# A change to a kernel

A Trainium2 kernel in raw Bass. Each change is traced through the code before it is run; then its result is given, and at the end why.

## The inputs

From the reference program:

~~~python
D_MODEL = 1024
BATCH = 1
SEQ = 256
DEPTH = 1
CHUNK = 64
D_MIX = D_MODEL
D_SSM = D_MIX // 2
SSM_GROUP = 16
N_SSM_GROUPS = D_SSM // SSM_GROUP
SSM_STATE = 64
D_ATT = D_MIX - D_SSM
HEAD_DIM = 64
N_HEADS = D_ATT // HEAD_DIM
Q_BLOCK = 128
N_EXPERTS = 64
TOP_K = 8
N_EXPERT_GROUPS = 8
TOPK_GROUPS = 4
D_EXPERT = 256
D_SHARED = 256
ROUTED_SCALE = 2.5
TOKEN_BLOCK = 128
EPS = 1e-6
DT_MIN = 1e-3
DT_MAX = 1e-1
LAMBDA_RE_MAX = -1e-4
kernel_name = "hymba_s5_stickbreak_moe_block"
_drawn_inputs = setup_inputs
def setup_inputs(seed: int = 0) -> dict:
    key = jax.random.key(seed)
    ks = jax.random.split(key, 32)
    f32 = jnp.float32
    L, G, P, H = DEPTH, N_SSM_GROUPS, SSM_STATE, SSM_GROUP
    nrm = lambda k, shape, s: jax.random.normal(k, shape, f32) * s
    gain = lambda k, shape: 1.0 + 0.01 * jax.random.normal(k, shape, f32)
    d_in = D_SSM + 3 * D_ATT
    return {
        "x": jax.random.normal(ks[0], (BATCH, SEQ, D_MODEL), f32),
        "g_mix": gain(ks[1], (L, D_MODEL)),
        "w_in": nrm(ks[2], (L, D_MODEL, d_in), D_MODEL ** -0.5),
        "lam_re": -0.5 + 0.01 * jax.random.normal(ks[3], (L, G, P), f32),
        "lam_im": jnp.pi * jnp.arange(P, dtype=f32)[None, None, :]
                  + 0.01 * jax.random.normal(ks[4], (L, G, P), f32),
        "b_re": nrm(ks[5], (L, G, P, H), (2.0 * H) ** -0.5),
        "b_im": nrm(ks[6], (L, G, P, H), (2.0 * H) ** -0.5),
        "c_re": nrm(ks[7], (L, G, H, P), (2.0 * P) ** -0.5),
        "c_im": nrm(ks[8], (L, G, H, P), (2.0 * P) ** -0.5),
        "d_skip": jax.random.normal(ks[9], (L, D_SSM), f32),
        "log_step": jax.random.uniform(ks[10], (L, G), f32, math.log(DT_MIN), math.log(DT_MAX)),
        "w_glu": nrm(ks[11], (L, D_SSM, D_SSM), D_SSM ** -0.5),
        "b_glu": nrm(ks[12], (L, D_SSM), 0.01),
        "g_q": gain(ks[13], (L, HEAD_DIM)),
        "g_k": gain(ks[14], (L, HEAD_DIM)),
        "g_out_ssm": gain(ks[15], (L, D_SSM)),
        "g_out_att": gain(ks[16], (L, D_ATT)),
        "w_out": nrm(ks[17], (L, D_MIX, D_MODEL), D_MIX ** -0.5),
        "g_ffn": gain(ks[18], (L, D_MODEL)),
        "w_router": nrm(ks[19], (L, D_MODEL, N_EXPERTS), D_MODEL ** -0.5),
        "router_bias": nrm(ks[20], (L, N_EXPERTS), 0.01),
        "e_w1": nrm(ks[21], (L, N_EXPERTS, D_MODEL, D_EXPERT), D_MODEL ** -0.5),
        "e_w3": nrm(ks[22], (L, N_EXPERTS, D_MODEL, D_EXPERT), D_MODEL ** -0.5),
        "e_w2": nrm(ks[23], (L, N_EXPERTS, D_EXPERT, D_MODEL), D_EXPERT ** -0.5),
        "s_w1": nrm(ks[24], (L, D_MODEL, D_SHARED), D_MODEL ** -0.5),
        "s_w3": nrm(ks[25], (L, D_MODEL, D_SHARED), D_MODEL ** -0.5),
        "s_w2": nrm(ks[26], (L, D_SHARED, D_MODEL), D_SHARED ** -0.5),
    }
def setup_inputs(seed=0):
    import zlib
    import numpy as np
    out = dict(_drawn_inputs(seed))
    spreads = {}
    factors = {}
    for name, (base, spread) in spreads.items():
        noise = np.random.default_rng([zlib.crc32(name.encode()), seed]).standard_normal(out[name].shape)
        drawn = base * np.exp(spread * noise) if base else spread * noise
        out[name] = __import__('jax').numpy.asarray(drawn.astype(out[name].dtype))
    for name, factor in factors.items():
        out[name] = (out[name] * factor).astype(out[name].dtype)
    return out
~~~

## The kernel

This version passes the check below. Parts that the changes do not touch are left out, as marked.

~~~python
from contextlib import ExitStack
import numpy as np
import concourse.bass as bass
from concourse import mybir
FP32 = mybir.dt.float32
BF16 = mybir.dt.bfloat16
I32 = mybir.dt.int32
ALU = mybir.AluOpType
ACT = mybir.ActivationFunctionType
AX = mybir.AxisListType
D = 1024
T = 256
DS = 512
KT = D // 128
G, P, H = 32, 64, 16
PR = G // 2
L = 8
C = T // L
NH, DH = 8, 64
E, TOPK, NG, GE, TOPG = 64, 8, 8, 8, 4
F = 256
SLOTS = 32
EB = 4
NB = E // EB
NPAIR = EB // 2
N_FIXED = 8
N_WIDE = 4
N_SMALL = 24
N_PLAIN = E - N_FIXED - N_WIDE - N_SMALL
MAX_EXTRA = 88
assert MAX_EXTRA % EB == 0 and MAX_EXTRA >= 2 * (T // 2 * TOPK // (SLOTS + 1)) + N_SMALL
PLAIN_AT = 2 * N_WIDE
EXTRA_AT = PLAIN_AT + N_PLAIN
SMALL_AT = EXTRA_AT + MAX_EXTRA
RANKED = SMALL_AT + N_SMALL
COLS = N_FIXED + RANKED
N_AHEAD = 4
FIRST_PLAIN = (N_FIXED + PLAIN_AT) // EB + N_AHEAD
N_NORMAL = FIRST_PLAIN + N_PLAIN // EB
N_LAST = N_SMALL // EB - N_AHEAD
FIRST_BATCHES = ("plain", "plain", "small", "small", "wide", "small", "small", "wide") + ("plain",) * 5
N_FIRST = len(FIRST_BATCHES)
# ... lines 43 to 51 left out
def times(rooms, s):
    return sum(s in r for r in rooms)
LOADS_BEHIND = N_FIRST - 1 - min([times(AT13, s) for s in HOME13] + [times(AT2, s) for s in HOME2])
MAX_FULL = MAX_EXTRA // EB
EPS = 1e-6
ROUTED_SCALE = 2.5
BIG = 3.0e38
TWO_PI = 2 * np.pi
PI_DOWN = 3.1415925
ROUND_MAGIC = 12582912.0
RSQRT_MAGIC = 1597463007.0
def two_pi_parts():
    parts, rest = [], TWO_PI
    for bits in (10, 10, 24):
        scale = 2.0 ** (bits - 1 - np.floor(np.log2(abs(rest))))
        part = float(np.round(rest * scale) / scale)
        parts.append(float(np.float32(part)))
        rest -= parts[-1]
    return parts
def build(nc, I, out):
    ctx = ExitStack()
    with ctx:
        def sb(name, words, dt=FP32, parts=128):
            return ctx.enter_context(nc.sbuf_tensor(name, [parts, words], dt))
        def sem(name):
            return ctx.enter_context(nc.semaphore(name))
        SLOT_W = 3 * 2048
# ... lines 79 to 88 left out
        ps = [ctx.enter_context(nc.psum_tensor(f"bank{i}", [128, 512], FP32)) for i in range(8)]
        GAINS = 2 * KT + 14
# ... lines 91 to 93 left out
        def piece(region, words, size):
            at = taken.get(words, 0)
            taken[words] = at + size
            assert at + size <= region.shape[1], (words, at + size)
            return region[:, at:at + size]
# ... lines 99 to 106 left out
        U = piece(ring, "s5", G * C)
        UV = U.rearrange("p (g c) -> p g c", g=G)
# ... lines 109 to 113 left out
        PW = [par(9 * PR).rearrange("p (k r) -> p k r", k=9) for _ in range(2)]
# ... lines 115 to 156 left out
        PG = rx(2 * EB * SLOTS).rearrange("p (a e s) -> p a e s", a=2, e=EB)
        PT = reg_d[:, 2048:2304].rearrange("p (a t) -> p a t", a=2)
# ... lines 159 to 175 left out
        def weights13(li, s):
            return slot13[s], w13_in[s], li * 16 + 16
        def weights2(li, s):
            return slot2[s], w2_in[s], li * 16 + 16
        def rooms_of(before, loads, table, home, end=None):
            if end is not None:
                again = set(sum(table is AT13 and END13[:end] or table is AT2 and END2[:end] or (), ()))
                return [loads + (times(table, s) + LOADS_BEHIND - N_FIRST + 1) if s in home else times(table, s) + (s in again)
                        for s in (END13 if table is AT13 else END2)[end]], (END13 if table is AT13 else END2)[end]
            it = 0 if before is None else before + 1
            if isinstance(it, int) and it < N_FIRST:
                slots = table[it] if len(table[it]) == EB else [table[it][i // 2] for i in range(EB)]
                return [times(table[:it], s) for s in slots], slots
            return [loads + (times(table, s) + LOADS_BEHIND - N_FIRST + 1) for s in home], home
# ... lines 190 to 243 left out
        step_ready a_ready th_ready exps_ready u_done u_evac U_ready qk_done qk_evac qk_normed
        v_done v_evac gq_ready qkT_done qkT_act
        Et_ready Bbar_ready G_ready E_done E_act K_done K_evac diag_ready T_zero T_dma V_done V_act VT_done S_ready
        z_done zc_ready e_ready ln_ready sp_ready L_ready zi_done w_ready wm_ready pv_done pv_act
# ... lines 248 to 253 left out
        S = {n: sem(n) for n in names}
        w13_in = [sem(f"w13_in{s}") for s in range(len(room13))]
        w2_in = [sem(f"w2_in{s}") for s in range(len(room2))]
        def chunked(ap):
            return ap.rearrange("p (c q a) -> p a q c", q=4, a=2)
        def y_bank(a):
            return 2 + 2 * a
# ... lines 261 to 288 left out
            def load13(s, e):
                sp.dma_start(room13[s], w13v[bass.ds(e, 1)].rearrange("o p w -> (o p) w")).then_inc(w13_in[s], 16)
            def load2(s, e):
                sp.dma_start(room2[s], w2v[bass.ds(e, 1)].rearrange("o p w -> (o p) w")).then_inc(w2_in[s], 16)
            def load_batch(experts_of, before):
                for p in range(NPAIR):
                    sp.wait_ge(S["up_done"], before * NPAIR + (p + 1))
                    for e in (2 * p, 2 * p + 1):
                        load13(HOME13[e], experts_of[e])
                sp.wait_ge(S["down_done"], before * 2 + 2)
                for e in range(EB):
                    load2(HOME2[e], experts_of[e])
# ... lines 301 to 328 left out
            def expert(at):
                return sp.value_load(experts[0:1, bass.ds(at, 1)], min_val=0, max_val=E - 1)
            def listed(at, step=1):
                return [expert(at + step * s) for s in range(EB)]
# ... lines 333 to 530 left out
        def _(pool):
            n = [0]
            def step(ins):
                n[0] += 1
                ins.then_inc(S["pool_chain"], 1)
                pool.wait_ge(S["pool_chain"], n[0])
# ... lines 537 to 549 left out
            def causal(buf, done):
                d = buf.rearrange("p (b t) -> p b t", b=3)[:, 0::2, :]
                nc.gpsimd.affine_select(out=d, in_=d, compare_op=ALU.is_gt, fill=0.0, base=0,
                                        pattern=[[0, 2], [1, 128]], channel_multiplier=-1).then_inc(S[done], 1)
# ... lines 554 to 568 left out
            def count_up(t, pattern, base):
                return nc.gpsimd.iota(t, pattern=pattern, base=base, channel_multiplier=0,
                                      allow_small_or_imprecise_dtypes=True)
# ... lines 572 to 580 left out
            nc.gpsimd.iota(e_col, pattern=[[0, 1]], base=0, channel_multiplier=1,
                           allow_small_or_imprecise_dtypes=True).then_inc(S["rx_ready"], 1)
        @block.tensor
        def _(pe):
            def mm(out_, lhsT, rhs, start=True, stop=True, **kw):
                return nc.tensor.matmul(out_, lhsT, rhs, start=start, stop=stop, **kw)
            for a in range(2):
                for k in range(KT):
# ... lines 589 to 594 left out
            def project_qk(n, halves):
                pe.wait_ge(S[("", "wq_in", "wk_in")[n]], 16)
                for a in halves:
                    for k in range(KT):
                        last = mm(ps[1 + n + 2 * a][:, :], hnT[:, k, 128 * a:128 * a + 128], w_in[:, n, k, :], k == 0, k == KT - 1)
                    last.then_inc(S["qk_done"], 1)
            def project_v(a, ks=range(KT)):
                for k in ks:
                    last = mm(ps[6 + a][:, :], hnT[:, k, 128 * a:128 * a + 128], w_in[:, 3, k, :], k == 0, k == KT - 1)
                if k == KT - 1:
                    last.then_inc(S["v_done"], 1)
            pe.wait_ge(S["xT_ready"], KT)
            project_qk(1, (0, 1))
            pe.wait_ge(S["ident_ready"], 1)
            pe.wait_ge(S["Et_ready"], 1)
            pe.wait_ge(S["u_evac"], 2)
            for n in range(8):
                if n >= 4:
                    pe.wait_ge(S["E_act"], n - 3)
                for m in range(4):
                    r, i = (4 * n + m) // 2, m % 2
                    last = nc.tensor.transpose(ps[(0, 1, 6, 7)[n % 4]][:, 128 * m:128 * m + 128],
                                               Et[i][:, 128 * r:128 * r + 128], ident[:, :])
                last.then_inc(S["E_done"], 1)
            project_qk(2, (0,))
            pe.wait_ge(S["E_act"], 8)
            pe.wait_ge(S["U_ready"], 1)
            for b in range(2):
                for i in range(4 * b, 4 * b + 4):
                    o = ps[b].rearrange("p (r i s) -> p r i s", r=2, i=2)[:, (i // 2) % 2, :, 64 * (i % 2):64 * (i % 2) + 64]
                    for q in range(4):
                        last = mm(o[32 * q:32 * q + 32], UV[:, 8 * q + i, :],
                                  EmV[:, 4 * q + i // 2, :, 64 * (i % 2):64 * (i % 2) + 64])
                last.then_inc(S["V_done"], 1)
            project_qk(2, (1,))
            pe.wait_ge(S["V_act"], 2)
            for i in range(2):
                for r in range(4):
                    last = nc.tensor.transpose(ps[i][:, 128 * r:128 * r + 128], Vs[:, 256 * r + 128 * i:256 * r + 128 * i + 128], ident[:, :])
                last.then_inc(S["VT_done"], 1)
            pe.wait_ge(S["Bbar_ready"], 1)
            pe.wait_ge(S["G_ready"], 1)
            pe.wait_ge(S["qk_evac"], 2)
            for n in range(4):
                for i in range(2):
                    for m in range(4):
                        for half in range(2):
                            rows = slice(64 * half, 64 * half + 64)
                            last = mm(ps[2 + 2 * half][32 * m:32 * m + H, 128 * n:128 * n + 128], Bbar[i][rows, 4 * n + m, :],
                                      GmV[i][rows, 4 * n + m, 0:8, :], i == 0, i == 1)
            last.then_inc(S["K_done"], 2)
            pe.wait_ge(S["wv_in"], 16)
            project_v(0)
            pe.wait_ge(S["qk_normed"], 2)
            pe.wait_ge(S["K_evac"], 8)
            for n in (0, 2, 1, 3):
                for m in range(2):
                    for a in range(2):
                        c0 = 512 * (n // 2) + 128 * (2 * (n % 2) + m)
                        last = nc.tensor.transpose(ps[2 + n][:, 256 * m + 128 * a:256 * m + 128 * a + 128],
                                                   qk[:, a, c0:c0 + 128], ident[:, :])
                last.then_inc(S["qkT_done"], 1)
            def scores_of_pair(m):
                if m >= 2:
                    pe.wait_ge(S["w_ready"], 2 * m - 2)
                for a in range(2):
                    for i in range(2):
                        rows, z = slice(64 * i, 64 * i + 64), ps[2 + (2 * m + i) % 4]
                        if a == 0:
                            mm(z[:, 0:256], kT[rows, m, 0:128], qT[rows, m, :], True, False, skip_group_check=True)
                        else:
                            mm(z[:, 256:384], kT[rows, m, 128:256], qT[rows, m, 128:256], False, False,
                               skip_group_check=True).then_inc(S["z_done"], 1)
            def add_logs(h):
                z, Lm = ps[2 + h % 4], attL[h % 2]
                pe.wait_ge(S["L_ready"], h + 1)
                mm(z[:, 0:256], negtri[:, :], Lm[:, 0:256], False, False, skip_group_check=True)
                mm(z[:, 128:256], negones[:, :], Lm[:, 256:384], False, False, skip_group_check=True)
                mm(z[:, 256:384], negtri[:, :], Lm[:, 256:384], False, True, skip_group_check=True).then_inc(S["zi_done"], 1)
            def values_of_pair(m):
                o = ps[6 + m % 2]
                if m == 0:
                    pe.wait_ge(S["v_evac"], 2)
                if m >= 2:
                    pe.wait_ge(S["pv_act"], m - 1)
                pe.wait_ge(S["wm_ready"], 2 * m + 2)
                for a in range(2):
                    for i in range(2):
                        h, rows = 2 * m + i, slice(64 * i, 64 * i + 64)
                        if a == 0:
                            mm(o[rows, 0:256], v[:, 0, DH * h:DH * h + DH], attW[h % 4][:, 0:256], True, False, skip_group_check=True)
                        else:
                            mm(o[rows, 128:256], v[:, 1, DH * h:DH * h + DH], attW[h % 4][:, 256:384], False, True,
                               skip_group_check=True).then_inc(S["pv_done"], 1)
            Sr, Si = (scan_t[n].rearrange("p (r c) -> p r c", r=PR) for n in (4, 5))
            def s5_output_pair(n):
                if n == 0:
                    pe.wait_ge(S["S_ready"], 1)
                    pe.wait_ge(S["T_dma"], L * 16)
                tile = lambda q, i: ps[i][32 * q:32 * q + 32, 128 * n:128 * n + 128]
                for w, st in enumerate((Sr, Si)):
                    for q in range(4):
                        r = 4 * q + n
                        for i in range(2):
                            rows = slice(64 * i, 64 * i + 64)
                            mm(tile(q, i), st[rows, r, :], GmV[w][rows, r, 1:9, :], w == 0, False)
                for i in range(2):
                    for q in range(4):
                        g = 8 * q + 2 * n + i
                        last = mm(tile(q, i), UV[:, g, :], TmV[:, g, :], False, True)
                    if n == 3:
                        last.then_inc(S["y5_done"], 1)
            pe.wait_ge(S["qkT_act"], 4)
            scores_of_pair(0)
            scores_of_pair(1)
            project_v(1, range(0, 4))
            pe.wait_ge(S["ones_ready"], 1)
            pe.wait_ge(S["negtri_ready"], 1)
            for m in range(NH // 2):
                add_logs(2 * m)
                if m == 1:
                    project_v(1, range(4, KT))
                if m >= 2:
                    s5_output_pair(m - 2)
                add_logs(2 * m + 1)
                if m >= 1:
                    values_of_pair(m - 1)
                if m < 2:
                    scores_of_pair(m + 2)
            s5_output_pair(2)
            values_of_pair(3)
            s5_output_pair(3)
            def sums_of_squares(sq, col, m):
                for a in range(2):
                    last = mm(ps[7][:, col + a:col + a + 1], sq[:, m, 128 * a:128 * a + 128], ones_col, m == 0 and a == 0, m == 3 and a == 1,
                              skip_group_check=True)
                if m == 3:
                    last.then_inc(S["sso_done"], 1)
            pe.wait_ge(S["pv_act"], 4)
            pe.wait_ge(S["wo_in"], 16)
            def project_attention(a):
                for hf in range(2):
                    for k in range(4):
                        last = mm(ps[2 + 2 * a + hf][:, :], mixT[:, 4 + k, 128 * a:128 * a + 128],
                                  w_out[:, 4 + k, 512 * hf:512 * hf + 512], k == 0, k == 3)
                        if a == 0 and hf == 0:
                            sums_of_squares(sqa, 2, k)
                    last.then_inc(S["opa_done"], 1)
            project_attention(0)
            pe.wait_ge(S["y5_gelu"], 2)
            for a in range(2):
                for q in range(4):
                    j = 2 * q + a
                    last = nc.tensor.transpose(ps[a][:, 128 * q:128 * q + 128], ygel[:, 128 * j:128 * j + 128], ident[:, :])
                last.then_inc(S["yT_done"], 1)
            pe.wait_ge(S["glu_in"], 16)
            pe.wait_ge(S["yT_act"], 1)
            pe.wait_ge(S["yT_dve"], 1)
            for m in range(4):
                for k in range(4):
                    last = mm(ps[m // 2][:, 256 * (m % 2):256 * (m % 2) + 256], w_glu[:, k, 128 * m:128 * m + 128],
                              mixT[:, k, :], k == 0, k == 3)
                last.then_inc(S["zg_done"], 1)
# ... lines 758 to 760 left out
            def project_state(a, hf):
                n = (0, 1, 7, 6)[2 * a + hf]
                if n == 7:
                    pe.wait_ge(S["sso_evac"], 1)
                for k in range(4):
                    last = mm(ps[n][:, :], mixT[:, k, 128 * a:128 * a + 128],
                              w_out[:, k, 512 * hf:512 * hf + 512], k == 0, k == 3)
                    if a == 0 and hf == 0:
                        sums_of_squares(sqs, 0, k)
                last.then_inc(S["ops_done"], 1)
            def turn_h(a):
                pe.wait_ge(S["h_ready"], a + 1)
                av = acc[:, D * a:D * a + D].rearrange("p (m k) -> p k m", k=KT)
                for k in range(KT):
                    last = nc.tensor.transpose(ps[2 + 2 * a + k // 4][:, 128 * (k % 4):128 * (k % 4) + 128], av[:, k, :], ident[:, :])
                last.then_inc(S["hT_done"], 1)
            def router_logits(a):
                pe.wait_ge(S["hT_act"], a + 1)
                pe.wait_ge(S["hT_dve"], a + 1)
                for k in range(KT):
                    last = mm(ps[7][:, E * a:E * a + E], hT[:, k, 128 * a:128 * a + 128], w_rt[:, k, :], k == 0, k == KT - 1)
                last.then_inc(S["lg_done"], 1)
            def shared_up(a, ks):
                for k in ks:
                    last = mm(ps[a][:, :], hT[:, k, 128 * a:128 * a + 128], sh13[:, k, :], k == 0, k == KT - 1)
                if k == KT - 1:
                    last.then_inc(S["sh_up"], 1)
                elif a == 1 and k in (3, 5):
                    last.then_inc(S["sh_part"], 1)
# ... lines 790 to 817 left out
            pe.wait_ge(S["slots_ready"], 1)
            for w, t in enumerate((pos[:, 0, 0:E], pos[:, 1, 0:E], gate[:, 0, 0:E], gate[:, 1, 0:E])):
                last = nc.tensor.transpose(ps[7][0:E, 128 * w:128 * w + 128], t, ident[:, :])
            nc.tensor.transpose(ps[2][0:E, 0:128], tot, ident[:, :]).then_inc(S["pgT_done"], 1)
            shared_up(0, range(7, KT))
            shared_up(1, range(6, KT))
            def count_extras():
                pe.wait_ge(S["cnt_done"], 1)
                mm(ps[5][0:E, 508:509], tri_b[0:E, 0:E], more_b[0:E, :])
                mm(ps[5][:, 509:510], ones_b[0:E, :], more_b[0:E, :]).then_inc(S["first_done"], 1)
            def list_items():
                pe.wait_ge(S["selx_ready"], 1)
                pe.wait_ge(S["pgT_evac"], 1)
                pe.wait_ge(S["rx_ready"], 1)
                for a in range(2):
                    mm(ps[4][:, RANKED * a:RANKED * a + RANKED], pgT[:, a, :], selx[0:E, :], True, False)
                    mm(ps[4][:, RANKED * a:RANKED * a + RANKED], ones_b[0:E, :], offs[0:E, :], False, True)
                    mm(ps[5][:, RANKED * a:RANKED * a + RANKED], pgT[:, 2 + a, :], selx[0:E, :])
                mm(ps[4][:, 2 * RANKED:2 * RANKED + N_SMALL], pgT[:, 4, :], selx[0:E, SMALL_AT:RANKED])
                mm(ps[5][0:1, 2 * RANKED:3 * RANKED], e_col[0:E, :], selx[0:E, :]).then_inc(S["extra_done"], 1)
            def gather_first(n):
                for k in (2 * n, 2 * n + 1):
                    o = ps[6 + n % 2][:, 256 * (k % 2):256 * (k % 2) + 256].rearrange("p (e a s) -> p a e s", e=EB, a=2)
                    for a in range(2):
                        last = mm(o[:, a], hs[:, a, k, :], P0[:, a])
                last.then_inc(S["gath_done"], 1)
# ... lines 844 to 863 left out
            for a in range(2):
                pe.wait_ge(S["sh_act"], a + 1)
                av = act_o[a].rearrange("p (m j) -> p j m", j=2)
                for j in range(2):
                    last = nc.tensor.transpose(ps[2 + a][:, 128 * j:128 * j + 128], av[:, j, :], ident[:, :])
                last.then_inc(S["sh_T"], 1)
            def up(it, p, before, kind, loads=None):
# ... lines 871 to 906 left out
            def turn(it, p, by=1):
                pe.wait_ge(S["act_ready"], it * NPAIR + (p + 1))
                av = act_o[p].rearrange("p (m j) -> p j m", j=2)
                for j in range(2):
                    last = nc.tensor.transpose(ps[p][:, 128 * j:128 * j + 128], av[:, j, :], ident[:, :])
                last.then_inc(S["t_done"], by)
            def down(it, a, before, kind, loads=None, end=None):
                li, slots = rooms_of(before, loads, AT2, HOME2, end)
                w2, arrived, landed = zip(*(weights2(li[i], slots[i]) for i in range(EB)))
                if a == 0:
                    pe.wait_ge(S["actT_ready"], it * NPAIR + NPAIR)
                    for e in range(EB):
                        pe.wait_ge(arrived[e], landed[e])
                for hf in range(2):
                    for j in range(2):
                        for e in range(EB):
                            if kind == "small":
                                t = actT[0][:, j, 32 * e:32 * e + 32]
                            else:
                                c0 = 64 * (e % 2) + SLOTS * a
                                t = actT[e // 2][:, j, c0:c0 + SLOTS]
                            last = mm(ps[y_bank(a) + hf][32 * e:32 * e + 32, :], t,
                                      w2[e][:, hf, j, :], j == 0, j == 1)
                last.then_inc(S["down_done"], 2 if kind == "small" else 1)
            def turn_slots(it, kind):
                pe.wait_ge(S["PG_ready"], it + 1)
                for a in range(2):
                    nc.tensor.transpose(ps[6 + a][:, 0:128], PG[:, a], ident[:, :]).then_inc(S["gt_done"], 1)
            def combine(it, kind, shared=False):
                for a in range(2):
                    pe.wait_ge(S["y_act"], it * 2 + (a + 1))
                    pe.wait_ge(S["y_dve"], it * 2 + (a + 1))
                    for hf in range(2):
                        bank = ps[y_bank(a) + hf]
                        if shared:
                            pe.wait_ge(S["sh_actT"], 2)
                            for j in range(2):
                                mm(bank[:, :], actT_s[a][:, j, :], sh2[:, j, 512 * hf:512 * hf + 512], j == 0, False)
                        mm(bank[:, :], PT[:, a, :], y_s[:, 0 if kind == "small" else a, 512 * hf:512 * hf + 512],
                           not shared, True).then_inc(S["comb_mm"], 1)
            def down_and_combine_last(it):
                w2 = [w.rearrange("p (f j n) -> p f j n", f=2, j=2) for w in last2]
                pe.wait_ge(S["actT_ready"], it * NPAIR + NPAIR)
                for hf in range(2):
                    pe.wait_ge(S["last_hi" if hf else "last_in"], 16 * EB)
                    for j in range(2):
                        for e in range(EB):
                            last = mm(ps[y_bank(0) + hf][32 * e:32 * e + 32, :], actT[0][:, j, 32 * e:32 * e + 32],
                                      w2[e][:, hf, j, :], j == 0, j == 1)
                    last.then_inc(S["down_done"], 1)
                for hf in range(2):
                    pe.wait_ge(S["y_act"], it * 2 + (hf + 1))
                    for a in range(2):
                        mm(ps[y_bank(a) + hf][:, :], PT[:, a, :], y_s[:, 0, 512 * hf:512 * hf + 512]).then_inc(S["comb_mm"], 1)
            def batch(before, kind="plain", was="plain", then="plain", shared=False, loads=None, end=None):
                it = 0 if before is None else before + 1
                small = then == "small"
                pe.wait_ge(S["xa"], it * 2 + 2)
                pe.wait_ge(S["xd"], it * 2 + 2)
                if kind == "small":
                    combine(before, was, shared)
                    turn_slots(it, kind)
                    up_all(it, before, loads, end)
                else:
                    up(it, 0, before, kind, loads)
                    if before is None:
                        list_items()
                    else:
                        combine(before, was, shared)
                    turn_slots(it, kind)
                    up(it, 1, before, kind, loads)
                turn(it, 0, 2 if kind == "small" else 1)
                pe.wait_ge(S["gm_act"], it + 1)
                pe.wait_ge(S["gm_dve"], it + 1)
                if then is not None:
                    pe.wait_ge(S["P_ready"], it + 2)
                    if before is None:
                        pe.wait_ge(S["parts_ready"], 1)
                    gather_slices(0, small)
                    gather_slices(1, small)
                if kind != "small":
                    turn(it, 1)
                if then is not None:
                    pe.wait_ge(S["xa"], it * 2 + 3)
                    gather_slices(2, small)
                    pe.wait_ge(S["xd"], it * 2 + 3)
                    gather_slices(3, small)
                if then is None:
                    pe.wait_ge(S["acc_added"], before * 4 + 4)
                    down_and_combine_last(it)
                    return
                for a in range(1 if kind == "small" else 2):
                    if before is None and a == 1:
                        pe.wait_ge(S["route_ready"], 1)
                    elif before is not None:
                        pe.wait_ge(S["acc_added"], before * 4 + (2 * a + 2))
                    down(it, a, before, kind, loads, end)
            count_extras()
            batch(None)
            for it in range(1, N_FIRST):
                batch(it - 1, FIRST_BATCHES[it], FIRST_BATCHES[it - 1],
# ... lines 1008 to 1017 left out
        def _(act):
            def copy(out_, in_, scale=1.0):
                return nc.scalar.activation(out_, in_, ACT.Copy, scale=scale)
            act.dma_start(dT[0:H, :], I["d_skip"]).then_inc(S["d_in"], 16)
            act.wait_ge(S["params_in"], 16)
            nc.scalar.activation(ls, ls, ACT.Exp).then_inc(S["step_ready"], 1)
            act.wait_ge(S["a_ready"], 1)
            nc.scalar.activation(mag, mag, ACT.Exp)
            nc.scalar.activation(rho, rho, ACT.Exp)
            act.wait_ge(S["xT_in"], 16)
            for k in range(1, KT, 2):
                copy(hnC[:, k, :], xT[:, k, :], scale=g_mix[:, k:k + 1]).then_inc(S["xC_odd"], 1)
            act.wait_ge(S["th_ready"], 1)
            nc.scalar.activation(sinv, th, ACT.Sin)
            nc.scalar.activation(cosv, th, ACT.Sin, scale=0.5).then_inc(S["exps_ready"], 1)
            for i, (arrived, rows, square) in enumerate((("x_in", acc, reg_b), ("nat_in", x_nat, x_nat))):
                act.wait_ge(S[arrived], 16)
                for a in range(2):
                    nc.scalar.activation(square[:, D * a:D * a + D], rows[:, D * a:D * a + D], ACT.Square,
                                         accum_out=ssx[:, 2 * i + a:2 * i + a + 1]).then_inc(S["ssx_ready"], 1)
            uvv = uev.rearrange("p (g a h) -> p a g h", g=G, a=2)
            act.wait_ge(S["rsx_ready"], 1)
            def evac_u(a):
                act.wait_ge(S["u_done"], a + 1)
                copy(uvv[:, a], ps[a][:, :].rearrange("p (g h) -> p g h", g=G), scale=rsx[:, a:a + 1]).then_inc(S["u_evac"], 1)
            evac_u(0)
            evac_u(1)
            def evac_qk(n):
                for a in range(2):
                    bank = ps[2 + n + 2 * a]
                    act.wait_ge(S["qk_done"], 2 * n + a + 1)
                    nc.scalar.activation(sqtmp[:, 1024 * a + 512 * n:1024 * a + 512 * n + 512], bank[:, :], ACT.Square, scale=rs_nat[:, a:a + 1])
                    copy(qk[:, a, 512 * n:512 * n + 512], bank[:, :], scale=rs_nat[:, a:a + 1]).then_inc(S["qk_evac"], 1)
            def evac_v(a):
                act.wait_ge(S["v_done"], a + 1)
                copy(v[:, a, :], ps[6 + a][:, :], scale=rs_nat[:, a:a + 1]).then_inc(S["v_evac"], 1)
            evac_qk(0)
            for n in range(8):
                act.wait_ge(S["E_done"], n + 1)
                copy(Em[:, 512 * n:512 * n + 512], ps[(0, 1, 6, 7)[n % 4]][:, :]).then_inc(S["E_act"], 1)
            act.wait_ge(S["U_ready"], 1)
            for b in range(2):
                act.wait_ge(S["V_done"], b + 1)
                copy(Vs[:, 512 * b:512 * b + 512], ps[b][:, :]).then_inc(S["V_act"], 1)
            evac_qk(1)
            for half in range(2):
                act.wait_ge(S["K_done"], half + 1)
                for m in range(4):
                    copy(Kv[:, 2 * m + half:G:8, :],
                         ps[2 + 2 * half][32 * m:32 * m + H, :].rearrange("p (n x) -> p n x", n=4)).then_inc(S["K_evac"], 1)
            act.wait_ge(S["gq_ready"], 1)
            evac_v(0)
            for i, n in enumerate((0, 2, 1, 3)):
                act.wait_ge(S["qkT_done"], i + 1)
                t, g = ((qT, gq), (kT, gk))[n // 2]
                m = 2 * (n % 2)
                copy(t[:, m:m + 2, :], ps[2 + n][:, :].rearrange("p (m t) -> p m t", m=2), scale=g).then_inc(S["qkT_act"], 1)
            def exp_log(h):
                act.wait_ge(S["zc_ready"], h + 1)
                nc.scalar.activation(attE[h % 2], attE[h % 2], ACT.Exp).then_inc(S["e_ready"], 1)
                act.wait_ge(S["e_ready"], h + 1)
                nc.scalar.activation(attE[h % 2], attE[h % 2], ACT.Ln, bias=ones_col).then_inc(S["ln_ready"], 1)
            def weights(h):
                act.wait_ge(S["zi_done"], h + 1)
                if h >= 4:
                    act.wait_ge(S["pv_done"], h - 3)
                nc.scalar.activation(attW[h % 4], ps[2 + h % 4][:, 0:384], ACT.Exp).then_inc(S["w_ready"], 1)
            def evac_pv(m):
                act.wait_ge(S["pv_done"], 2 * m + 2)
                src = ps[6 + m % 2][:, 0:256].rearrange("p (c q a) -> p a q c", q=4, a=2)
                nc.scalar.activation(sqa[:, m, :].rearrange("p (a q c) -> p a q c", a=2, q=4), src, ACT.Square)
                copy(mixT[:, 4 + m, :].rearrange("p (a q c) -> p a q c", a=2, q=4), src, scale=g_oa[:, m:m + 1]).then_inc(S["pv_act"], 1)
            nc.scalar.preload_act_table_set("natural_log_exp_and_others")
            exp_log(0)
            exp_log(1)
            exp_log(2)
            exp_log(3)
            for h in range(NH):
                if 2 <= h < NH - 2 and h != 3:
                    exp_log(h + 2)
                weights(h)
                if h == 2:
                    evac_v(1)
                if h == 3:
                    exp_log(h + 2)
                if h >= 3 and h % 2 == 1:
                    evac_pv((h - 3) // 2)
            evac_pv(3)
            for i in range(2):
                act.wait_ge(S["y5_done"], i + 1)
                nc.scalar.activation(ygel.rearrange("p (j i b h) -> p b i j h", j=L, i=4, b=2)[:, i],
                                     ps[i][:, :].rearrange("p (i j h) -> p i j h", i=4, j=L), ACT.Gelu_apprx_tanh).then_inc(S["y5_gelu"], 1)
            act.wait_ge(S["yT_done"], 1)
            copy(mixV[:, 0], ps[0][:, :].rearrange("p (q m c) -> p q m c", q=4, m=4)).then_inc(S["yT_act"], 1)
            for m in range(4):
                act.wait_ge(S["zg_done"], 2 * (m // 2) + 2)
                nc.scalar.activation(sigt[:, m, :], ps[m // 2][:, 256 * (m % 2):256 * (m % 2) + 256], ACT.Sigmoid,
                                     bias=b_glu[:, m:m + 1]).then_inc(S["sig_ready"], 1)
            for a in range(2):
                act.wait_ge(S["h_ready"], 1 + a)
                nc.scalar.activation(reg_b[:, D * a:D * a + D], acc[:, D * a:D * a + D], ACT.Square,
                                     accum_out=ssx[:, a:a + 1]).then_inc(S["ssh_ready"], 1)
                act.wait_ge(S["hT_done"], a + 1)
                for k in range(4, KT):
                    last = copy(hT[:, k, 128 * a:128 * a + 128], ps[3 + 2 * a][:, 128 * (k - 4):128 * (k - 4) + 128],
                                scale=g_ffn[:, k:k + 1])
                last.then_inc(S["hT_act"], 1)
            act.wait_ge(S["rsh_ready"], 2)
            act.wait_ge(S["lg_done"], 2)
            for a in range(2):
                last = nc.scalar.activation(scores[:, a], ps[7][:, E * a:E * a + E], ACT.Sigmoid, scale=rsh[:, a:a + 1])
            last.then_inc(S["scores_ready"], 1)
            act.wait_ge(S["hs_ready"], 2)
            copy(parts[0], hs).then_inc(S["p1_ready"], 1)
            def shared_silu(a):
                act.wait_ge(S["sh_up"], a + 1)
                nc.scalar.activation(silu_o[a], ps[a][:, 0:256], ACT.Silu, scale=rsh[:, a:a + 1]).then_inc(S["sh_silu"], 1)
            act.wait_ge(S["pgT_done"], 1)
            copy(pgT[:, 0:4, :], ps[7][0:E, :].rearrange("p (w t) -> p w t", w=4))
            copy(pgT[:, 4, :], ps[2][0:E, 0:128]).then_inc(S["pgT_evac"], 1)
            shared_silu(0)
            shared_silu(1)
            def gathered(g, n, small=False):
                act.wait_ge(S["gath_done"], g * 4 + (2 * n + 1))
                w = 128 if small else 256
                for k in (4 * n, 4 * n + 1):
                    last = copy(xTg[:, k, 0:w], ps[6][:, 256 * (k % 2):256 * (k % 2) + w], scale=g_ffn[:, k:k + 1])
                last.then_inc(S["xa"], 1)
            def silu(it, p, by=1):
                act.wait_ge(S["up_done"], it * NPAIR + (p + by))
                nc.scalar.activation(silu_o[p], ps[p][:, 0:256], ACT.Silu).then_inc(S["silu_done"], by)
            def turned(it, p, by=1):
                act.wait_ge(S["t_done"], it * NPAIR + (p + 1))
                copy(actT[p], ps[p][:, 0:256].rearrange("p (j s) -> p j s", j=2)).then_inc(S["actT_ready"], by)
            def y_out(it, a, by=1):
                act.wait_ge(S["down_done"], it * 2 + (a + 1))
                copy(y_s[:, a, 0:512], ps[y_bank(a)][:, :]).then_inc(S["y_act"], by)
            gathered(0, 0)
            gathered(0, 1)
            act.wait_ge(S["rest_ready"], 1)
            copy(parts[1], rest).then_inc(S["p2_ready"], 1)
            for a in range(2):
                act.wait_ge(S["sh_T"], a + 1)
                copy(actT_s[a], ps[2 + a][:, 0:256].rearrange("p (j s) -> p j s", j=2)).then_inc(S["sh_actT"], 1)
            def slots_out(it):
                act.wait_ge(S["gt_done"], it * 2 + 1)
                copy(PT[:, 0, :], ps[6][:, 0:128]).then_inc(S["gm_act"], 1)
            def batch(it, kind="plain", then="plain"):
                by = 2 if kind == "small" else 1
# ... lines 1167 to 1180 left out
                if then is None:
                    for hf in range(2):
                        act.wait_ge(S["down_done"], it * 2 + (hf + 1))
                        copy(y_s[:, 0, 512 * hf:512 * hf + 512], ps[y_bank(0) + hf][:, :]).then_inc(S["y_act"], 1)
                    return
                y_out(it, 0, by)
# ... lines 1187 to 1202 left out
        def _(dve):
            n = [0]
            def step(ins):
                n[0] += 1
                ins.then_inc(S["dve_chain"], 1)
                dve.wait_ge(S["dve_chain"], n[0])
            def tt(out_, a, b, op):
                return nc.vector.tensor_tensor(out_, a, b, op)
            def ts(out_, a, s1, op0, s2=None, op1=ALU.bypass):
                return nc.vector.tensor_scalar(out_, a, s1, s2, op0, op1)
            def stt(out_, a, s1, b, op0, op1):
                return nc.vector.scalar_tensor_tensor(out=out_, in0=a, scalar=s1, in1=b, op0=op0, op1=op1)
# ... lines 1215 to 1224 left out
            def cmul(outs, x, y, tmps, done=step):
                ta, tb, tc, td = tmps
                tt(ta, x[0], y[0], ALU.mult)
                tt(tb, x[1], y[1], ALU.mult)
                tt(tc, x[0], y[1], ALU.mult)
                step(tt(td, x[1], y[0], ALU.mult))
                tt(outs[0], ta, tb, ALU.subtract)
                done(tt(outs[1], tc, td, ALU.add))
# ... lines 1233 to 1266 left out
            def over_h(w):
                return w.unsqueeze(2).to_broadcast([128, PR, H])
# ... lines 1269 to 1283 left out
                def over(w):
                    return w.unsqueeze(1).to_broadcast([128, count, PR, H])
# ... lines 1286 to 1301 left out
            def token_scales():
                dve.wait_ge(S["ssx_ready"], 4)
                y = rsqrt_of_mean(ssx, 4, D)
                nc.vector.tensor_copy(rsx4, y).then_inc(S["rsx_ready"], 1)
# ... lines 1306 to 1338 left out
            ts(gq, gq, float(DH) ** -0.5, ALU.mult).then_inc(S["gq_ready"], 1)
            s3 = [w.rearrange("p (r c) -> p r c", r=PR) for w in scan_t]
            s4 = [w.rearrange("p (q r c) -> p q r c", q=4, r=4) for w in scan_t]
            V4 = [ps[i][:, :].rearrange("p (r q c) -> p q r c", r=4, q=4) for i in range(2)]
            R1 = [w[:, 1:33, :].rearrange("p c r -> p r c") for w in rot]
            R4 = [w[:, 1:33, :].rearrange("p c (q r) -> p q r c", q=4) for w in rot]
            def scan_turn():
                dve.wait_ge(S["VT_done"], 2)
                tt(s4[0], V4[0], R4[0], ALU.mult)
                tt(s4[1], V4[1], R4[1], ALU.mult)
                tt(s4[2], V4[1], R4[0], ALU.mult)
                tt(s4[3], V4[0], R4[1], ALU.mult)
                step(nc.vector.tensor_copy(s3[6], rho.unsqueeze(2).to_broadcast([128, PR, C])))
                nc.vector.memset(s3[6][:, :, 0:1], 0.0)
                tt(s3[0], s3[0], s3[1], ALU.add)
                step(tt(s3[2], s3[2], s3[3], ALU.subtract))
            w_ = C - 1
            Rw = [x[:, :, 0:w_] for x in R1]
            g_r, g_i = s3[1][:, :, 0:w_], s3[3][:, :, 0:w_]
            def scan_piece(n):
                if n == 0:
                    nc.vector.tensor_tensor_scan(scan_t[1], scan_t[6], scan_t[0], 0.0, ALU.mult, ALU.add)
                elif n == 1:
                    step(nc.vector.tensor_tensor_scan(scan_t[3], scan_t[6], scan_t[2], 0.0, ALU.mult, ALU.add))
                elif n == 2:
                    tt(s3[0][:, :, 0:w_], g_r, Rw[0], ALU.mult)
                elif n == 3:
                    tt(s3[2][:, :, 0:w_], g_i, Rw[1], ALU.mult)
                elif n == 4:
                    tt(s3[6][:, :, 0:w_], g_r, Rw[1], ALU.mult)
                elif n == 5:
                    nc.vector.memset(s3[4][:, :, 0:1], 0.0)
                    nc.vector.memset(s3[5][:, :, 0:1], 0.0)
                    step(tt(s3[7][:, :, 0:w_], g_i, Rw[0], ALU.mult))
                elif n == 6:
                    tt(s3[4][:, :, 1:C], s3[0][:, :, 0:w_], s3[2][:, :, 0:w_], ALU.subtract)
                elif n == 7:
                    tt(s3[5][:, :, 1:C], s3[6][:, :, 0:w_], s3[7][:, :, 0:w_], ALU.add).then_inc(S["S_ready"], 1)
            dve.wait_ge(S["K_evac"], 8)
            tt(Kv[:, :, 0:H], Kv[:, :, 0:H], Kdiag, ALU.add).then_inc(S["diag_ready"], 1)
            def clamp(h):
                dve.wait_ge(S["z_done"], h + 1)
                if h >= 2:
                    dve.wait_ge(S["sp_ready"], h - 1)
                ts(attE[h % 2], ps[2 + h % 4][:, 0:384], 80.0, ALU.min).then_inc(S["zc_ready"], 1)
            def softplus(h):
                dve.wait_ge(S["ln_ready"], h + 1)
                if h >= 2:
                    dve.wait_ge(S["zi_done"], h - 1)
                tt(attL[h % 2], attE[h % 2], ps[2 + h % 4][:, 0:384], ALU.max).then_inc(S["sp_ready"], 1)
            scan_turn()
            clamp(0)
            clamp(1)
            for h in range(NH):
                softplus(h)
                if h < NH - 2:
                    clamp(h + 2)
                if h == 1:
                    scan_piece(0)
                    scan_piece(1)
                elif 2 <= h < 5:
                    scan_piece(2 * h - 2)
                    scan_piece(2 * h - 1)
            dve.wait_ge(S["sso_done"], 1)
            step(nc.vector.tensor_copy(sso[:, 2:4], ps[7][:, 2:4]))
            y = rsqrt_of_mean(sso[:, 2:4], 2, DS)
            step(nc.vector.tensor_copy(rso[:, 2:4], y))
            def add_projection(a, hf, bank, col):
                part = acc[:, D * a + 512 * hf:D * a + 512 * hf + 512]
                return stt(part, bank[:, :], rso[:, col + a:col + a + 1], part, ALU.mult, ALU.add)
            def add_attention(a):
                for hf in range(2):
                    dve.wait_ge(S["opa_done"], 2 * a + hf + 1)
                    last = add_projection(a, hf, ps[2 + 2 * a + hf], 2)
                last.then_inc(S["oa_added"], 1)
            dve.wait_ge(S["yT_done"], 2)
            nc.vector.tensor_copy(mixV[:, 1], ps[1][:, :].rearrange("p (q m c) -> p q m c", q=4, m=4)).then_inc(S["yT_dve"], 1)
            add_attention(0)
            dve.wait_ge(S["zg_done"], 4)
            for m in range(4):
                dve.wait_ge(S["sig_ready"], m + 1)
                last = tt(mixT[:, m, :], mixT[:, m, :], sigt[:, m, :], ALU.mult)
            step(last)
            for m in range(4):
                tt(sqs[:, m, :], mixT[:, m, :], mixT[:, m, :], ALU.mult).then_inc(S["sqs_ready"], 1)
            for m in range(4):
                ts(mixT[:, m, :], mixT[:, m, :], g_os[:, m:m + 1], ALU.mult).then_inc(S["ys_ready"], 1)
            add_attention(1)
            dve.wait_ge(S["sso_done"], 2)
            nc.vector.tensor_copy(sso[:, 0:2], ps[7][:, 0:2]).then_inc(S["sso_evac"], 1)
            dve.wait_ge(S["sso_evac"], 1)
            y = rsqrt_of_mean(sso[:, 0:2], 2, DS)
            step(nc.vector.tensor_copy(rso[:, 0:2], y))
            def add_state(a, hf):
                dve.wait_ge(S["ops_done"], 2 * a + hf + 1)
                return add_projection(a, hf, ps[(0, 1, 7, 6)[2 * a + hf]], 0)
            def turned_h(a):
                dve.wait_ge(S["hT_done"], a + 1)
                for k in range(4):
                    last = ts(hT[:, k, 128 * a:128 * a + 128], ps[2 + 2 * a][:, 128 * k:128 * k + 128], g_ffn[:, k:k + 1], ALU.mult)
                last.then_inc(S["hT_dve"], 1)
            def scale_h(a):
                dve.wait_ge(S["ssh_ready"], a + 1)
                y = rsqrt_of_mean(ssx[:, a:a + 1], 1, D)
                nc.vector.tensor_copy(rsh[:, a:a + 1], y).then_inc(S["rsh_ready"], 1)
                ts(hs[:, a], acc[:, D * a:D * a + D].rearrange("p (m k) -> p k m", k=KT), y, ALU.mult).then_inc(S["hs_ready"], 1)
# ... lines 1445 to 1489 left out
            def place(g, at):
                nc.vector.tensor_copy(gate_b, gate[:, :, bass.ds(at, EB)])
                nc.vector.tensor_copy(pos_b, pos[:, :, bass.ds(at, EB)]).then_inc(S["slots_copied"], 1)
                dve.wait_ge(S["slots_copied"], g + 1)
                to = P0 if isinstance(g, int) and g == 0 else Pm
                for a in range(2):
                    last = tt(to[:, a], iota.unsqueeze(1).to_broadcast([128, EB, SLOTS]),
                              pos_b[:, a].unsqueeze(2).to_broadcast([128, EB, SLOTS]), ALU.is_equal)
                last.then_inc(S["P_ready"], 1)
            def place_gates(g):
                dve.wait_ge(S["P_ready"], g + 1)
                of = P0 if isinstance(g, int) and g == 0 else Pm
                for a in range(2):
                    last = tt(PG[:, a], of[:, a], gate_b[:, a].unsqueeze(2).to_broadcast([128, EB, SLOTS]), ALU.mult)
                last.then_inc(S["PG_ready"], 1)
# ... lines 1505 to 1550 left out
            def take_list():
                dve.wait_ge(S["extra_done"], 1)
                n = RANKED
                step(nc.vector.tensor_copy(pos[:, :, N_FIXED:COLS], ps[4][:, 0:2 * n].rearrange("p (a k) -> p a k", a=2)))
                nc.vector.tensor_copy(pos[:, 1, N_FIXED + SMALL_AT:COLS], ps[4][:, 2 * n:2 * n + N_SMALL])
                nc.vector.tensor_copy(gate[:, :, N_FIXED:COLS], ps[5][:, 0:2 * n].rearrange("p (a k) -> p a k", a=2))
                nc.vector.tensor_copy(experts[0:1, :], ps[5][0:1, 2 * n:3 * n]).then_inc(S["route_ready"], 1)
            def gathered(g, n, small=False):
                dve.wait_ge(S["gath_done"], g * 4 + (2 * n + 2))
                w = 128 if small else 256
                for k in (4 * n + 2, 4 * n + 3):
                    last = ts(xTg[:, k, 0:w], ps[7][:, 256 * (k % 2):256 * (k % 2) + w], g_ffn[:, k:k + 1], ALU.mult)
                last.then_inc(S["xd"], 1)
            def shared_activate(a):
                dve.wait_ge(S["sh_silu"], a + 1)
                stt(act_o[a], ps[a][:, 256:512], rsh[:, a:a + 1], silu_o[a], ALU.mult, ALU.mult).then_inc(S["sh_act"], 1)
# ... lines 1567 to 1578 left out
            def activate(it, p, by=1):
                dve.wait_ge(S["silu_done"], it * NPAIR + (p + 1))
                tt(act_o[p], silu_o[p], ps[p][:, 256:512], ALU.mult).then_inc(S["act_ready"], by)
            def y_out(it, a, by=1):
                dve.wait_ge(S["down_done"], it * 2 + (a + 1))
                nc.vector.tensor_copy(y_s[:, a, 512:1024], ps[y_bank(a) + 1][:, :]).then_inc(S["y_dve"], by)
            def slots_out(it):
                dve.wait_ge(S["gt_done"], it * 2 + 2)
                nc.vector.tensor_copy(PT[:, 1, :], ps[7][:, 0:128]).then_inc(S["gm_dve"], 1)
            def add_batch(it, added, order=(0, 1, 2, 3)):
                if added is not None:
                    dve.wait_ge(S["acc_added"], added)
                for n, c in enumerate(order):
                    dve.wait_ge(S["comb_mm"], it * 4 + (n + 1))
                    part = acc[:, 512 * c:512 * c + 512]
                    tt(part, part, ps[2 + c][:, :], ALU.add).then_inc(S["acc_added"], 1)
# ... lines 1595 to 1637 left out
def kernel(**inputs):
# ... lines 1639 to 1648 left out
    half_gain = lambda name: _np.tile(get(name).reshape(DH, 1), (2, 1))
# ... lines 1650 to 1668 left out
    for name in laid:
        a = _np.ascontiguousarray(laid[name])
        arrays[f"in_{name}"] = a
        args[name] = nc.dram_tensor(f"in_{name}", a.shape, _mybir.dt.from_np(a.dtype), kind="ExternalInput").ap()
    out = nc.dram_tensor("out_h", (128, 2 * D), FP32, kind="ExternalOutput").ap()
# ... lines 1674 to 1677 left out
~~~

## The check

Each version is built for the chip and then run in the instruction-level simulator with its race detector on. The run must end, and the outputs must be finite and agree with the reference within bounds. A version can fail by a data race, a semaphore race, a deadlock, NaN or inf, wrong values, a read of memory that it has not written, or a refusal by the build. The simulator fills memory that was never written with NaN and refuses most reads of bytes that still belong to an earlier tile.

## Change 1, to the kernel above

~~~diff
--- before.py
+++ after.py
@@ -655,6 +655,8 @@
                                                    qk[:, a, c0:c0 + 128], ident[:, :])
                 last.then_inc(S["qkT_done"], 1)
             def scores_of_pair(m):
+                if m == 2:
+                    pe.wait_ge(S["qkT_act"], 4)
                 if m >= 2:
                     pe.wait_ge(S["w_ready"], 2 * m - 2)
                 for a in range(2):
@@ -704,7 +706,7 @@
                         last = mm(tile(q, i), UV[:, g, :], TmV[:, g, :], False, True)
                     if n == 3:
                         last.then_inc(S["y5_done"], 1)
-            pe.wait_ge(S["qkT_act"], 4)
+            pe.wait_ge(S["qkT_act"], 2)
             scores_of_pair(0)
             scores_of_pair(1)
             project_v(1, range(0, 4))
@@ -954,7 +956,6 @@
                             last = mm(ps[y_bank(0) + hf][32 * e:32 * e + 32, :], actT[0][:, j, 32 * e:32 * e + 32],
                                       w2[e][:, hf, j, :], j == 0, j == 1)
                     last.then_inc(S["down_done"], 1)
-                for hf in range(2):
                     pe.wait_ge(S["y_act"], it * 2 + (hf + 1))
                     for a in range(2):
                         mm(ps[y_bank(a) + hf][:, :], PT[:, a, :], y_s[:, 0, 512 * hf:512 * hf + 512]).then_inc(S["comb_mm"], 1)
@@ -1386,9 +1387,9 @@
                 if h >= 2:
                     dve.wait_ge(S["zi_done"], h - 1)
                 tt(attL[h % 2], attE[h % 2], ps[2 + h % 4][:, 0:384], ALU.max).then_inc(S["sp_ready"], 1)
-            scan_turn()
             clamp(0)
             clamp(1)
+            scan_turn()
             for h in range(NH):
                 softplus(h)
                 if h < NH - 2:
~~~

### Trace

1. The diff, in order.
- Hunk 1: `scores_of_pair(m)` gains `pe.wait_ge(S["qkT_act"], 4)` at m == 2. It touches `qT`, `kT` and banks 2 to 5.
- Hunk 2: the wait before `scores_of_pair(0)` falls from `qkT_act` 4 to 2.
- Hunk 3: in `down_and_combine_last` the two `hf` loops become one. It touches banks 2 to 5, `y_s`, `PT`, `down_done`, `y_act`, `comb_mm`.
- Hunk 4: on VectorE `scan_turn()` moves behind `clamp(0)` and `clamp(1)`. It touches banks 0 and 1, `scan_t`, `attE`, banks 2 and 3.

2. Hunks 1 and 2, the producers. TensorE runs `for n in (0, 2, 1, 3)` and transposes into `ps[2 + n]`, so the banks come in the order 2, 4, 3, 5, with `qkT_done` 1, 2, 3, 4. ScalarE runs `for i, n in enumerate((0, 2, 1, 3))`, waits for `qkT_done` i + 1, copies `ps[2 + n][:, :]` and increments `qkT_act`:
- i=0, n=0: bank 2 into `qT[:, 0:2]`, count 1.
- i=1, n=2: bank 4 into `kT[:, 0:2]`, count 2.
- i=2, n=1: bank 3 into `qT[:, 2:4]`, count 3.
- i=3, n=3: bank 5 into `kT[:, 2:4]`, count 4.

3. Are the operands ready at count 2? Pair 0 reads `kT[rows, 0, ...]` and `qT[rows, 0, :]`; pair 1 reads index 1. Both lie in `0:2`, written by counts 1 and 2. Pairs 2 and 3 read `2:4`, and the new wait at m == 2 covers pair 2, with pair 3 behind it in TensorE order. The operand side closes.

4. Are the output banks free at count 2? The output is `z = ps[2 + (2 * m + i) % 4]`. Pair 0 gives i=0 bank 2 and i=1 bank 3; pair 1 gives banks 4 and 5. Banks 2 and 4 have been read out by count 2. Bank 3 is read by the i=2 copy, which signals count 3, and bank 5 by the i=3 copy, which signals count 4.

5. Does anything else order the bank 3 write behind that copy? After `pe.wait_ge(S["qkT_act"], 2)` the first trip of pair 0 is a=0, i=0 into bank 2, then a=0, i=1: `mm(z[:, 0:256], ..., True, False)` into bank 3. With m = 0 neither wait inside the function applies. ScalarE's i=2 copy waits only on `qkT_done` 3, which lets it follow the transposes and says nothing about the later matmul. No semaphore path runs from the read of bank 3 to this write. The write covers columns 0 to 255 of all partitions, over bytes that the copy reads (0 to 511). So the same bytes are read and written by two engines with no order between them.

6. The same holds at pair 1, i=1: bank 5 is written with the last ordering still count 2, while the i=3 copy reads bank 5. The Trainium skill's PSUM page says a TensorE write and a ScalarE read of one bank and quadrant at once is a collision, that semaphores must guard by bank, and that colliding reads return wrong data. If the matmul lands first, `qT[:, 2:4]` also receives scores in place of queries.

7. Hunk 3, it = last. hf=0: down into bank 2, `down_done` it*2+1; ScalarE copies bank 2 into `y_s[:, 0, 0:512]`, `y_act` it*2+1; TensorE then writes banks 2 and 4. hf=1: down into bank 3, then `y_act` it*2+2, then banks 3 and 5. The first trip needs only the first `down_done`, so no cycle forms. The four `comb_mm` increments keep their order 2, 4, 3, 5. Bank 2 is overwritten only after ScalarE's copy. The hunk is sound as printed; VectorE's last `add_batch` call lies in left-out lines.

8. Hunk 4. Can `clamp(0)` block for ever before `scan_turn`? It waits for `z_done` 1, which comes from pair 0 and needs `qkT_act`; neither needs `scan_turn`. `VT_done` 2 was raised earlier in TensorE order. `S_ready` is first needed at `s5_output_pair(0)`, in trip m=2, long after. `softplus(0)` still follows both. No cycle. Whether `attE` shares bytes with anything that `scan_turn` reads is in left-out lines.

9. Weighing. The unordered pair in steps 4 and 5 is present on every schedule and is reached in attention, long before the expert batches. Hunk 3 brings no printed fault, and hunk 4 none beyond an unseen layout. Wrong values could follow from the same overlap, but the race detector should meet the accesses on bank 3 first. The forecast is a data race between the score matmul into `ps[3]` and ScalarE's copy out of it.

Verdict before the run: it fails with a data race (chance of passing: 3 in 100).

### Result

The version failed with a data race.

~~~text
PsumBankConflict: PSUM bank conflict (core 0): PE WRITE(bank3) and the earlier Activation READ(bank3) both use PSUM bank 3, partitions 0-31, and nothing orders them: the earlier instruction is Activation instruction #46 and engine PE is only synchronized with Activation instructions through #45.
Prior Instruction I-4610 : ACT Activation wait:S[qkT_done]>=3 out=[dt.float32@reg_c_set+1536:[[3072, 128], [1, 512]]] in=[dt.float32@bank3_set:[[512, 128], [1, 512]], 0, dt.float32@first_in_set+28:[[78, 128], [1, 1]], 0] func=ActivationFunctionType.Copy  update:S[qkT_act]++1
Current Instruction I-1677 :  PE Matmult out=[dt.float32@bank3_set:[[512, 128], [1, 256]]] in=[dt.float32@reg_c_set+197632:[[3072, 64], [1, 256]], dt.float32@reg_c_set+198656:[[3072, 64], [1, 128]]] start_tensor_calc=True stop_tensor_calc=False tile_size=(64, 128) tile_position=(64, 0) 
~~~

## Trying a fix

Steps 4 to 6 found this fault: bank 3 in the message is pair 0's second output, and Activation #46, waiting for `qkT_done` 3, is the i=2 copy; PE is ordered only through #45. Bank 3 needs `qkT_act` 3, and bank 5 needs 4.

~~~diff
--- before.py
+++ after.py
@@ -662,4 +662,6 @@
                 for a in range(2):
                     for i in range(2):
+                        if m < 2 and a == 0 and i == 1:
+                            pe.wait_ge(S["qkT_act"], 3 + m)
                         rows, z = slice(64 * i, 64 * i + 64), ps[2 + (2 * m + i) % 4]
                         if a == 0:
~~~

Pair 0 still starts at count 2 in bank 2, waits for 3 before bank 3, and pair 1 waits for 4 before bank 5. All four copies wait for transposes already issued, and nothing ahead of them on ScalarE waits for a score matmul, so no cycle forms. The wait at m == 2 becomes redundant and harmless. The remaining risk is a buffer overlap in left-out lines exposed by the moved `scan_turn()`, or a fault in the merged last loop; neither shows in the printed code. Chance of passing: 91 in 100.

The patched version passed the check.

The run confirms that counts 3 and 4, waited for before banks 3 and 5, restore the missing order; the patched version was not run on a chip. The patch cures the fault and keeps pair 0's start at count 2. The a = 1 matmul into bank 2 also queues behind the wait for 3, although its operands and its bank are ready at count 2. Issuing both bank 2 matmuls before that wait would avoid this. Hunks 3 and 4 were not tested alone.

## Why change 1 failed

Two engines that use one PSUM bank and quadrant must be ordered, even where the operands are already ready. The rule comes from the message and from the Trainium skill's PSUM page. Before the change, the wait for `qkT_act` 4 put all four copies ahead of every score matmul.

The page says the hardware does not arbitrate, so a chip would be harmed whenever the two overlap.

The trace in hindsight. The forecast was right. Step 4 decided it, by separating operands ready at count 2 from banks released at count 2; step 5 found the pair in the message. Step 5 is false in "bytes that the copy reads (0 to 511)": the copy reads 512 float32 columns, bytes 0 to 2047, and the matmul writes bytes 0 to 1023. The overlap stands. The bank 5 fault of step 6 is not named by the message and was not run alone; the patched version orders that bank as well. It keeps the merged loop of step 7 and the `scan_turn()` move of step 8, so its pass speaks against the doubts there about left-out `add_batch` calls and the `attE` layout, for the simulator only.

To carry over. When a wait on a count of PSUM evacuations is lowered, check two lists against the new count: the operands it has delivered and the banks it has released for the next matmuls. An evacuation order that suits the operands need not match the order in which the banks are reused.
